# A change to a kernel

A Trainium2 kernel in raw Bass. Each change is traced through the code before it is run; then its result is given, and at the end why.

## The inputs

From the reference program:

~~~python
D_MODEL = 1024
BATCH = 1
SEQ = 512
DEPTH = 2
N_A_LAYERS = DEPTH // 2
N_B_LAYERS = DEPTH - N_A_LAYERS
CONV_WIDTH = 31
N_HEADS = 16
HEAD_DIM = D_MODEL // N_HEADS
D_FF = 4 * D_MODEL
D_PLE = 256
Q_BLOCK = 128
EPS = 1e-6
NEG_BIG = -1e30
DEPTH_2 = 1
LRU_WIDTH = 512
LRU_HEADS = 8
LRU_HEAD_DIM = LRU_WIDTH // LRU_HEADS
LRU_CONV = 4
LRU_C = 8.0
MOBA_HEADS = 8
MOBA_HEAD_DIM = 64
MOBA_WIDTH = MOBA_HEADS * MOBA_HEAD_DIM
MOBA_BLOCK = 256
MOBA_TOPK = 3
MOBA_Q_CHUNK = 16
MEM_LEN = 256
XATTN_HEADS = 4
XATTN_HEAD_DIM = 128
XATTN_WIDTH = XATTN_HEADS * XATTN_HEAD_DIM
N_BRANCH = 3
IN_COLS = 2 * LRU_WIDTH + 3 * MOBA_WIDTH + XATTN_WIDTH + N_BRANCH * D_MODEL
D_FF_2 = 3 * D_MODEL
FFN_CONV = 3
NORM_EPS = 1e-6
_drawn_inputs = setup_inputs
def setup_inputs(seed=0):
    out = dict(first_inputs(seed))
    for name, value in second_inputs(seed + 1).items():
        if name != "x":
            out[name + "_2"] = value
    return out
def setup_inputs(seed=0):
    import zlib
    import numpy as np
    out = dict(_drawn_inputs(seed))
    spreads = {}
    factors = {'mix_norm': 2.74,
     'conv_b_pw1': 5.219,
     'conv_b_dw': 2.767,
     'conv_ln_b': 5.596,
     'kv_norm': 4.45,
     'ple_norm': 8.0,
     'mix_norm_gain_2': 3.655,
     'lru_b_a_2': 29.157,
     'lru_b_x_2': 8.0,
     'mem_norm_gain_2': 8.0,
     'ffn_norm_gain_2': 10.471,
     'ffn_conv_b_2': 29.439,
     'final_norm_gain_2': 22.872,
     'lru_conv_b_2': 3.156}
    for name, (base, spread) in spreads.items():
        noise = np.random.default_rng([zlib.crc32(name.encode()), seed]).standard_normal(out[name].shape)
        drawn = base * np.exp(spread * noise) if base else spread * noise
        out[name] = __import__('jax').numpy.asarray(drawn.astype(out[name].dtype))
    for name, factor in factors.items():
        out[name] = (out[name] * factor).astype(out[name].dtype)
    return out
~~~

## The kernel

This version passes the check below. Parts that the changes do not touch are left out, as marked.

~~~python
from contextlib import ExitStack
import concourse.bass as bass
from concourse import mybir
F32 = mybir.dt.float32
F32R = mybir.dt.float32r
BF16 = mybir.dt.bfloat16
ALU = mybir.AluOpType
ACT = mybir.ActivationFunctionType
AX = mybir.AxisListType
P = 128
S = 512
D = 1024
# ... lines 13 to 72 left out
def build(nc, hbm, out):
# ... lines 74 to 135 left out
    with ExitStack() as ctx:
# ... lines 137 to 492 left out
        def _(pe):
# ... lines 494 to 710 left out
            def head_attention(at, n, queries, keys, values, before):
                t0, N = at["step"], 4 * n
# ... lines 713 to 746 left out
                for i in range(N + 4):
                    if i < N:
                        S_(i)
                    if 3 <= i < N + 3:
# ... lines 751 to 765 left out
            def memory_attention():
                at, N = xat, 16
# ... lines 768 to 793 left out
                for i in range(N + 4):
                    if i < N:
                        S_(i)
                    if i in (1, N):
                        slab_ws(Pos(gxg["slab"] + i // N), Pos(gxg["blk"] + i // N), A)
                    if 3 <= i < N + 3:
# ... lines 800 to 890 left out
        def _(act):
# ... lines 892 to 1146 left out
            def head_attention(at, X, k0, n):
                t0, N = at["step"], 4 * n
# ... lines 1149 to 1163 left out
                for i in range(N + 3):
                    for s in (2 * i, 2 * i + 1):
                        if i >= 3:
                            C_(s - 6)
                        if i < N:
# ... lines 1169 to 1186 left out
            def memory_attention():
                at, N = xat, 16
# ... lines 1189 to 1202 left out
                for i in range(N + 3):
                    if i >= 3:
                        C_(i - 3)
                    if i < N:
# ... lines 1207 to 1331 left out
        def _(v):
# ... lines 1333 to 1555 left out
            v.wait_ge(rstd_done, gate[0]["norm"] + 1)
            for k in range(8):
                bp = Pos(gq["blk"])
                wait_blk(v, bp, k)
                b = bp.slot(4, k)
                stt(qT[:, k], gp[:, b], 0.125, rstd[:], ALU.mult, ALU.mult).then_inc(evac[b], 1)
                for n in range(2 * k - 2, min(2 * k, 8)):
                    if n >= 0:
                        low_h(kvsplit, n, A, "kv")
                if k == 5:
                    v.wait_ge(wf_hi_done, 1)
                    tt(wf_parts[:, :, 32:48], wf[:], f32(wf_parts[:, :, 0:16]), ALU.subtract).then_inc(wf_split, 1)
            def v_blocks(at, dst, n):
                for s in range(n):
                    for t in range(QB):
                        bp = Pos(at["blk"] + 4 * s)
                        wait_blk(v, bp, t)
                        b = bp.slot(4, t)
                        v.tensor_scalar(dst[:, t, HALF * s:HALF * s + HALF], gp[:, b], rcol[:, t:t + 1], None,
                                        ALU.mult).then_inc(evac[b], 1)
            R = slice(0, 16)
            f_, ax, e, z, z2, pl = T[R, 0], T[R, 1], T[R, 2], T[R, 3], U[R, 0], U[R, 1]
            chain = [0]
            def link(ins):
                chain[0] += 1
                ins.then_inc(f_chain, 1)
                v.wait_ge(f_chain, chain[0])
            def log1p_z(e, z, z2, rd, lk):
                lk(v.tensor_scalar(z2, e, 2.0, None, ALU.add))
                lk(v.reciprocal(rd, z2))
                lk(tt(z, e, rd, ALU.mult))
                lk(tt(z2, z, z, ALU.mult))
            def log1p_series(z, z2, pl, lk):
                lk(v.tensor_scalar(pl, z2, ATANH[-1], None, ALU.mult))
                for cf in ATANH[-2::-1]:
                    lk(stt(pl, pl, cf, z2, ALU.add, ALU.mult))
                lk(stt(pl, pl, 1.0, z, ALU.add, ALU.mult))
            for k in range(8):
                scaled(kT[:, k], Pos(gk["blk"]), k)
                if k == 0:
                    v.wait_ge(f_stat, 1)
                    link(tt(f_, ms[R, 2], rstd[R], ALU.mult))
                    link(tt(z2, ms[32:48, 2], rstd[32:48], ALU.mult))
                    link(tt(f_, f_, z2, ALU.add))
                    v.tensor_scalar(f_, f_, par[R, COL["b_f"]:COL["b_f"] + 1], None, ALU.add).then_inc(f_v, 1)
                    v.wait_ge(f_v, 1)
                    stt(ax, f_, -1.0, f_, ALU.mult, ALU.max).then_inc(f_v, 1)
                if k == 1:
                    v.wait_ge(f_exp, 1)
                    log1p_z(e, z, z2, ax, link)
                if k == 3:
                    log1p_series(z, z2, pl, link)
                if k == 5:
                    link(v.tensor_scalar(f_, f_, 0.0, None, ALU.min))
                    link(stt(pl, pl, 2.0, f_, ALU.mult, ALU.subtract))
                    link(v.memset(z2, 1.0))
                    v.tensor_tensor_scan(z, z2, pl, 0.0, ALU.mult, ALU.add).then_inc(f_v, 1)
            v.wait_ge(col_done, 1)
            v_blocks(gv, v_s, 2)
            def head_attention(at, X, k0, n, bias_of, ready):
                t0, N = at["step"], 4 * n
                def B_(s):
                    j, qb, hh = s // 8, ROW_TILE[s // 2 % 4], s % 2
                    w = (qb + 1) * P
                    if s % 8 < 2:
                        ready(2 * j + hh)
                    v.wait_ge(scored, t0 + s + 1)
                    if s >= 8:
                        v.wait_ge(transposed, t0 + s - 7)
                    v.sem_inc(step_open, 1)
                    v.tensor_tensor_reduce(prob_of[2 * qb + hh][:, 0:w], (ms, gp)[s // 2 % 2][:, hh, 0:w], bias_of(2 * j + hh, qb, w), -1.0, 3e38,
                                           ALU.add, ALU.min, nmax[:, s % 8:s % 8 + 1]).then_inc(biased, 1)
                def R_(i):
                    r, qb = 2 * i % 8, ROW_TILE[i % 4]
                    v.wait_ge(exped, t0 + 2 * i + 2)
                    v.reciprocal(rinv[:, r:r + 2], rsum[:, r:r + 2]).then_inc(sum_inv, 2)
                    v.wait_ge(sum_inv, t0 + 2 * i + 2)
                    for hh in range(2):
                        p = prob_of[2 * qb + hh][:, 0:(qb + 1) * P]
                        v.tensor_scalar(p, p, rinv[:, r + hh:r + hh + 1], None, ALU.mult).then_inc(weighted, 1)
                def L_(j):
                    v.wait_ge(hi_done, at["split"] + j + 1)
                    tt(X[1][:, k0 + j], gp[:, 2 + j % 2], f32(X[0][:, k0 + j]), ALU.subtract).then_inc(lo_done, 1)
                for i in range(N + 1):
# ... lines 1640 to 1649 stand in the diff
            for k in range(9):
                if k < 8:
                    add_h(Pos(wo["blk"]), k)
                if k >= 1:
                    prep(wo, k - 1, B, "ffn1")
            chain_sp = [0]
            def link_sp(ins):
                chain_sp[0] += 1
                ins.then_inc(sp_chain, 1)
                v.wait_ge(sp_chain, chain_sp[0])
            lam = par[:, COL["lam"]:COL["lam"] + 4]
            link_sp(stt(sp[:, 0], lam, -1.0, lam, ALU.mult, ALU.max))
            v.wait_ge(sp_e, 1)
            log1p_z(sp[:, 1], sp[:, 2], sp[:, 3], sp[:, 5], link_sp)
            log1p_series(sp[:, 2], sp[:, 3], sp[:, 4], link_sp)
            link_sp(v.tensor_scalar(sp[:, 6], lam, -1.0, 0.0, ALU.mult, ALU.max))
            link_sp(stt(sp[:, 6], sp[:, 4], 2.0, sp[:, 6], ALU.mult, ALU.add))
            link_sp(v.tensor_scalar(sp[:, 7], sp[:, 6], 4.0, None, ALU.mult))
            assert chain_sp[0] == SP_OPS
            ffn_layer(1, B, A)
            def link_fin(ins, n):
                ins.then_inc(fin_chain, 1)
                v.wait_ge(fin_chain, n)
            v.wait_ge(col_stat, 2)
            link_fin(v.tensor_scalar(colv[:], ms[:, 1, 0:QB], EPS, None, ALU.add), 1)
            link_fin(v.reciprocal(colv[:], colv[:]), 2)
            link_fin(tt(colv2[:], ms[:, 1, QB:2 * QB], colv[:], ALU.mult), 3)
            link_fin(v.tensor_scalar(colv2[:], colv2[:], EPS, None, ALU.add), 4)
            link_fin(v.reciprocal(colv2[:], colv2[:]), 5)
            tt(colv2[:], colv2[:], colv[:], ALU.mult).then_inc(col_var, 1)
            diagonal(2, fin_diag)
            diagonal(3, var_diag)
            v.wait_ge(row_done, 3)
            v.tensor_copy(rstd[:], ms[:, 0]).then_inc(fin_rows, 1)
            v.wait_ge(fin_rows, 1)
            for k in range(4):
                bp = Pos(gqx["blk"])
                wait_blk(v, bp, k)
                stt(qx[:, k], gp[:, bp.slot(4, k)], float(P) ** -0.5, rstd[:], ALU.mult, ALU.mult).then_inc(evac[bp.slot(4, k)], 1)
            v.wait_ge(row_done, 4)
            v.tensor_copy(var[:], ms[:, 2]).then_inc(fin_rows, 1)
            def memory_attention():
                at, N = xat, 16
                t0 = at["step"]
                def M_(i):
                    v.wait_ge(scored, t0 + i + 1)
                    v.tensor_reduce(nmax[:, i % 4:i % 4 + 1], ms[:, i % 2, 0:MEM], AX.X, ALU.max, negate=True).then_inc(biased, 1)
                def R_(i):
                    r = i % 4
                    v.wait_ge(exped, t0 + i + 1)
                    v.reciprocal(rinv[:, r:r + 1], rsum[:, r:r + 1]).then_inc(sum_inv, 1)
                    v.wait_ge(sum_inv, t0 + i + 1)
                    p = prob[:, r, 0:MEM]
                    v.tensor_scalar(p, p, rinv[:, r:r + 1], None, ALU.mult).then_inc(weighted, 1)
                def L_(j):
                    v.wait_ge(hi_done, at["split"] + j + 1)
                    tt(b_lo[:, 4 + j], gp[:, 2 + j % 2], f32(b_hi[:, 4 + j]), ALU.subtract).then_inc(lo_done, 1)
# ... lines 1707 to 1716 stand in the diff
                at = br[n]
                for half in range(2):
                    bp = Pos(at["blk"] + 8 * half)
                    if n != 2 and half:
                        v.wait_ge(gm_done, at["gm"] + 4)
                    for c in range(4):
                        scaled(T[:, c], bp, c)
                    for c in range(4):
                        v.wait_ge(sg_done, at["sg"] + 4 * half + c + 1)
                        wait_blk(v, bp, 4 + c)
                        b, m = bp.slot(4, 4 + c), merged[:, 4 * half + c]
                        if n == 2:
                            tt(m, gp[:, b], T[:, c], ALU.mult).then_inc(evac[b], 1)
                        else:
                            tt(T[:, c], gp[:, b], T[:, c], ALU.mult).then_inc(evac[b], 1)
                            wait_evac(v, bp, 4 + c)
                            tt(m, m, T[:, c], ALU.add).then_inc(gm_done, 1)
                        if n == 1 and half:
                            low(mrg["split"], c, a_lo[:, c], merged[:, c], a_hi[:, c])
            v.wait_ge(pad_zero, 2)
            for j in range(4):
                scaled(xap[:, j, 3:], Pos(gxg["blk"]), j)
            for j in range(4):
                scaled(ga[:, j], Pos(gxg["blk"] + 4), j)
                for t in range(4):
                    src = xap[:, j, t:t + S]
                    if t == 0:
                        wait_evac(v, Pos(gxg["blk"]), j)
                        m = v.tensor_scalar(xc[:, j], src, col("lru_w", j), col("lru_b", j), ALU.mult, ALU.add)
                    else:
                        v.wait_ge(xa_c, 4 * j + t)
                        m = stt(xc[:, j], src, col("lru_w", 4 * t + j), xc[:, j], ALU.mult, ALU.add)
                    m.then_inc(xa_c, 1)
            lch = [0]
            def link_l(ins):
                lch[0] += 1
                ins.then_inc(l_chain, 1)
                v.wait_ge(l_chain, lch[0])
            def lru_move(j):
                for hh in range(2):
                    v.wait_ge(l_gate, 2 * j + hh + 1)
                    v.tensor_copy(km[64 * hh:64 * hh + 64, 1], ms[64 - 64 * hh:128 - 64 * hh, hh]).then_inc(l_moved, 1)
            def lru_root(j):
                v.wait_ge(l_act, 5 * j + 4)
                if j:
                    v.wait_ge(lo_done, lru["split"] + j)
                link_l(v.tensor_scalar(U[:, 0], km[:, 3], 1.0, None, ALU.add))
                link_l(v.reciprocal(U[:, 0], U[:, 0]))
                link_l(v.tensor_scalar(km[:, 2], U[:, 0], 2.0, -1.0, ALU.mult, ALU.add))
            def lru_input(j):
                v.wait_ge(l_act, 5 * j + 5)
                link_l(tt(ms[:, 3], ms[:, 3], U[:, 0], ALU.mult))
                link_l(stt(ms[:, 3], ms[:, 3], 2.0, km[:, 1], ALU.mult, ALU.mult))
                link_l(tt(ms[:, 3], ms[:, 3], xc[:, j], ALU.mult))
            def lru_scan(j):
                link_l(v.tensor_tensor_scan(ms[:, 2], km[:, 2], ms[:, 3], 0.0, ALU.mult, ALU.add))
                v.wait_ge(gelu_done, j + 1)
                tt(ms[:, 3], ms[:, 2], ga[:, j], ALU.mult).then_inc(l_y, 1)
            def lru_low(j):
                low(lru["split"], j, b_lo[:, j], ms[:, 3], b_hi[:, j])
            def gate_in(half, c):
                scaled(T[:, c], Pos(br[2]["blk"] + 8 * half), c)
            def gate_out(half, c):
                bp = Pos(br[2]["blk"] + 8 * half)
                v.wait_ge(sg_done, br[2]["sg"] + 4 * half + c + 1)
                wait_blk(v, bp, 4 + c)
                b = bp.slot(4, 4 + c)
                tt(merged[:, 4 * half + c], gp[:, b], T[:, c], ALU.mult).then_inc(evac[b], 1)
            for half in range(2):
                gate_in(half, 0)
                gate_in(half, 1)
                lru_move(2 * half)
                lru_root(2 * half)
                gate_in(half, 2)
                lru_input(2 * half)
                gate_in(half, 3)
                lru_scan(2 * half)
                gate_out(half, 0)
                lru_low(2 * half)
                gate_out(half, 1)
# ... lines 1797 to 1987 left out
~~~

## The check

Each version is built for the chip and then run in the instruction-level simulator with its race detector on. The run must end, and the outputs must be finite and agree with the reference within bounds. A version can fail by a data race, a semaphore race, a deadlock, NaN or inf, wrong values, a read of memory that it has not written, or a refusal by the build. The simulator fills memory that was never written with NaN and refuses most reads of bytes that still belong to an earlier tile. The race detector takes semaphore waits and drains, with what follows from them, as order. Queue order serves between TensorE's matmuls and transposes, except in the row-tile case below; on another engine it does not order a compute instruction's write after an earlier compute instruction's read, whatever the distance. It also counts as data races, when nothing orders them, two engines on one PSUM bank and 32-partition quadrant, reads included; two matmuls from different row tiles of one tiling mode into one bank and quadrant; and two Pool instructions in which different Q7 cores both read or both write the same 16 partitions, the cores being counted from each operand's start partition. A wait on an engine's compute instruction covers its earlier compute instructions. Most reads of SBUF or PSUM bytes last written under another tensor's name are refused, padding included.

## Change 1, to the kernel above

~~~diff
--- before.py
+++ after.py
@@ -1640,10 +1640,10 @@
                     if i < N:
                         B_(2 * i)
                         B_(2 * i + 1)
+                    if i >= 9 and i % 4 == 1:
+                        L_((i - 9) // 4)
                     if i:
                         R_(i - 1)
-                    if i >= 8 and i % 4 == 0:
-                        L_(i // 4 - 2)
                 L_(n - 1)
             head_attention(fox, A, 0, 8, lambda r, qb, w: fbias[:, r % 4, 0:w],
                            lambda r: v.wait_ge(bias_ready[r % 4], 16 * (r // 4 + 1)))
@@ -1707,10 +1707,10 @@
                 for i in range(N + 1):
                     if i < N:
                         M_(i)
+                    if i >= 9 and i % 4 == 1:
+                        L_((i - 9) // 4)
                     if i:
                         R_(i - 1)
-                    if i >= 8 and i % 4 == 0:
-                        L_(i // 4 - 2)
                 L_(3)
             memory_attention()
             def branch(n, last=False):
~~~

### Trace

1. The hunks, in diff order.
 - Hunk 1, vector `head_attention`: the call to `L_` moves from after `R_(i - 1)` to before it. Its condition goes from `i >= 8 and i % 4 == 0`, index `i // 4 - 2`, to `i >= 9 and i % 4 == 1`, index `(i - 9) // 4`. `L_(j)` touches PSUM bank `gp[:, 2 + j % 2]`, `X[0][:, k0 + j]`, `X[1][:, k0 + j]`, and semaphores `hi_done` and `lo_done`.
 - Hunk 2, vector `memory_attention`: the same edit. There `L_` touches `gp[:, 2 + j % 2]`, `b_hi[:, 4 + j]`, `b_lo[:, 4 + j]`, `hi_done` and `lo_done`.

2. Does the later place make a slot arrive too late within the loop? `L_(0)` now runs at i = 9, after `B_(18)` and `B_(19)`. Those wait on `scored` to t0+20 and `transposed` to t0+12. Before, it ran at i = 8 after `R_(7)`. In program order exactly `B_(18)` and `B_(19)` are now added ahead of it. PE issues `S_(i)` for i = 9 and carries its later stages three or more trips behind, up to `range(N + 4)`. The group j = 2 that reuses bank 2 begins at tile 8, whose later stages lie beyond trip 9. `S_(9)` therefore comes before them in PE's program, so on the printed lines the two extra `B_` waits are not fed by work that needs `L_(0)`. The exact bank guard on PE is in left-out lines.

3. Does moving `L_` before `R_(i - 1)` change any data it uses? `R_` works on `rinv`, `rsum` and `prob_of`; `L_` works on `gp`, `X[0]` and `X[1]`. The buffers are disjoint, and `v.wait_ge(hi_done, at["split"] + j + 1)` still precedes the subtraction. That question is settled by the wait, which travels inside `L_`.

4. Trip count of hunk 1. The printed call is `head_attention(fox, A, 0, 8, ...)`, so n = 8, `N = 4 * n` = 32, and `for i in range(N + 1)` gives i = 0..32.
 - Old: i = 8, 12, 16, 20, 24, 28, 32 give `L_(0)` to `L_(6)`; then `L_(n - 1)` gives `L_(7)`. Eight calls.
 - New: i = 9, 13, 17, 21, 25, 29 give j = 0, 1, 2, 3, 4, 5. The next value, i = 33, lies outside the range. Then `L_(7)`. Seven calls.
 `L_(6)` is never issued. `X[1][:, 6]` keeps whatever it held, and `lo_done` gets seven increments instead of eight.

5. Trip count of hunk 2. N = 16, i = 0..16. Old: 8, 12, 16 give j = 0, 1, 2, then `L_(3)`: four. New: 9, 13 give j = 0, 1; 17 is out of range; then `L_(3)`: three. `L_(2)` is lost, so `b_lo[:, 6]` is not written here and `lo_done` falls a second increment short.

6. Who notices? `lo_done` is compared with planned running totals, as the `at["split"]` offsets show for its partner `hi_done`. A printed wait is `v.wait_ge(lo_done, lru["split"] + j)` in `lru_root`, for j > 0. All of vector's earlier split work counts toward that total, and the missing `L_` calls leave it low. There the vector queue would wait for an increment that only its own earlier instructions could have supplied. Later increments sit behind the wait.

7. Does something stop earlier? After `fox` the vector engine runs `add_h(Pos(wo["blk"]), k)`, which needs the output projection from PE. That projection multiplies the hi and lo parts in `A`. PE's wait lines are left out, but a wait for the eighth low part, split + 8, sees only split + 7. Vector is then held in `add_h` waiting for PE, while PE waits on `lo_done`: a cycle.

8. Could stale `X[1][:, 6]` be reported instead? A wait for split + 7 can be met by `L_(7)`, so column 6 might be read stale. `low_h(kvsplit, n, A, "kv")` appears to have filled the low half of `A` earlier, so that read would be of finite bytes, and the run still cannot complete past the short count.

9. Ranking: the lost increment is certain on every schedule, since the Python loop bounds fix it. Stale low parts could only show as wrong values in a run that ends. The forecast is a hang, most likely at the output projection after the first attention, and at the latest at vector's own wait in `lru_root`.

Verdict before the run: it deadlocks (chance of passing: 2 in 100).

### Result

The version deadlocked.

~~~text
DeadlockException: Deadlock detected!
simulate(): machine quiescent with 22 timeline(s) still parked — deadlock:
  core 0 I-10588: parked on SemWait { wait: SyncWait { sync_type: semaphore, id: 106, ant_name: Some("evacuated0"), wait_mode: sem_ge_imm, wait_value: Some(37), wait_reg: None }, receive_overhead_ns: 8 }
  core 0 I-13472: parked on SemWait { wait: SyncWait { sync_type: semaphore, id: 104, ant_name: Some("blk_done"), wait_mode: sem_ge_imm, wait_value: Some(145), wait_reg: None }, receive_overhead_ns: 7 }
  core 0 I-244: parked on SemWait { wait: SyncWait { sync_type: semaphore, id: 111, ant_name: Some("lo_done"), wait_mode: sem_ge_imm, wait_value: Some(88), wait_reg: None }, receive_overhead_ns: 0 }
[cut]
~~~

## Trying a fix

Steps 4 and 5 found it: `L_(6)` and `L_(2)` are never issued. The printed wait for `lo_done` at 88 is for the short total; `blk_done` at 145 and `evacuated0` at 37 likely follow from that shortage. Both loop tails must supply the missing call.

~~~diff
--- before.py
+++ after.py
@@ -1645,4 +1645,5 @@
                     if i:
                         R_(i - 1)
+                L_(n - 2)
                 L_(n - 1)
             head_attention(fox, A, 0, 8, lambda r, qb, w: fbias[:, r % 4, 0:w],
@@ -1712,4 +1713,5 @@
                     if i:
                         R_(i - 1)
+                L_(2)
                 L_(3)
             memory_attention()
~~~

The loops issue j up to n - 3, so the two tail calls restore eight and four increments, each index once and in order. The restored calls follow the last `R_`, exactly where they stood before the change. The remaining risk is the moved calls: each now stands behind two more `B_` calls or one more `M_`. A bank guard in PE's left-out lines could close a cycle there, but bank reuse appears to begin only three trips later. Chance of passing: 91 in 100.

The patched version passed the check.

The run confirms that both loops with the restored calls end and agree with the reference; it tried the two tail calls together, so neither is proven alone, and the patched version was not run on a chip. The patch cures the fault. It gives up the new place for `L_(6)` and `L_(2)`, which run after the last `R_` as before the change; issuing them on trip i = N after `R_(N - 1)` would give the same program order. The links named with "likely", and the bank guard, were guesses at left-out lines.

## Why change 1 failed

The rule is arithmetic in the printed loops: the trips on which a condition holds, together with the closing call, must issue every index once. Before the change the last matching trip was i = N itself, in both loops, so the range just reached the call before the closing one. One trip later lies outside it.

A chip would hang too (not run): the wait needs an increment that the program no longer issues ahead of it, and the later ones sit behind it, which the Trainium skill's page on debugging hangs lists as an unsatisfiable set of semaphore waits.

The trace in hindsight. Steps 4 and 5 decided it, and both counts hold. Step 7 gave the cycle through the output projection that the parked waits suggest; PE's wait there was inferred from left-out lines, and the parked `lo_done` wait supports it without naming the engine. Step 8's claim that `low_h` "appears to have filled" the stale column with finite bytes rests on the unprinted body of `low_h` and stays open. The second lost call, `L_(2)`, is real, but the failing run likely stopped before it. Step 2 left PE's bank guard open; the patched version keeps the later place for the calls inside the loops and ends, which settles it for the simulator.

To carry over. When a call inside a software-pipelined loop is moved to a later trip, list the trips on which its condition holds up to the last value of the range, and check that the loop and the closing calls together still issue every index once, ahead of the waits that count on it.
